# A change to a kernel

A Trainium2 kernel in raw Bass. Each change is traced through the code before it is run; then its result is given, and at the end why.

## The inputs

From the reference program:

~~~python
D_MODEL = 2048
BATCH = 1
SEQ = 512
DEPTH = 2
W_CONV = D_MODEL // 2
HEAD_DIM = 64
N_Q_HEADS = (D_MODEL // 2) // HEAD_DIM
N_KV_HEADS = N_Q_HEADS // 4
GQA_GROUP = N_Q_HEADS // N_KV_HEADS
W_ATT = N_Q_HEADS * HEAD_DIM
W_KV = N_KV_HEADS * HEAD_DIM
W_MIX = W_CONV + W_ATT
IN_SPLITS = [W_CONV, W_CONV, W_CONV, W_ATT, W_KV, W_KV, W_ATT]
W_IN = sum(IN_SPLITS)
CONV_WIDTH = 31
CONV_PAD = CONV_WIDTH // 2
WINDOW = 128
BLK = 128
NUM_BUCKETS = 32
MAX_DISTANCE = 128
PLE_DIM = 256
EPS = 1e-6
NEG = -1e30
DEPTH_2 = 1
N_MIXERS = 3
NORM_EPS = 1e-6
NEG_INF = -1e30
TINY = 1e-30
Q_BLOCK = 128
N_BUCKETS = 32
BUCKET_MAX_DIST = 2048
N_BIAS_HEADS = 16
LRU_WIDTH = D_MODEL
LRU_BLOCKS = 8
LRU_BLOCK_W = LRU_WIDTH // LRU_BLOCKS
CONV_W = 4
LRU_C = 8.0
DIL_PATTERNS = ((128, 1), (512, 4), (2048, 16))
N_DIL = len(DIL_PATTERNS)
DIL_HEADS = 16
DIL_HEAD_DIM = 64
DIL_WIDTH = DIL_HEADS * DIL_HEAD_DIM
DIL_IN_COLS = N_DIL * 3 * DIL_WIDTH + DIL_WIDTH
NSA_HEADS = 16
WIN = 512
def setup_inputs(seed=0):
    out = dict(first_inputs(seed))
    for name, value in second_inputs(seed + 1).items():
        if name != "x":
            out[name + "_2"] = value
    return out
def setup_inputs(seed=0):
    import zlib
    import numpy as np
    out = dict(_drawn_inputs(seed))
    spreads = {}
    factors = {'norm_g': 5.199,
     'conv_b': 3.633,
     'cln_g': 6.242,
     'cln_b': 6.936,
     'sink': 8.0,
     'pe_g': 15.867,
     'a_b_r_2': 40.429,
     'a_b_i_2': 8.0,
     'a_conv_b_2': 2.743}
    for name, (base, spread) in spreads.items():
        noise = np.random.default_rng([zlib.crc32(name.encode()), seed]).standard_normal(out[name].shape)
        drawn = base * np.exp(spread * noise) if base else spread * noise
        out[name] = jnp.asarray(drawn.astype(out[name].dtype))
    for name, factor in factors.items():
        out[name] = (out[name] * factor).astype(out[name].dtype)
    return out
~~~

## The kernel

This version passes the check below. Parts that the changes do not touch are left out, as marked.

~~~python
import concourse.bass as bass
from concourse import mybir
from contextlib import ExitStack, contextmanager
D = 2048
S = 512
P = 128
NT = D // P
DEPTH = 2
WC = D // 2
CT = WC // P
DH = 64
HQ, HKV, GQ = 16, 4, 4
TAPS = 31
MID = TAPS // 2
BLK = 128
NB = S // BLK
PK = 2
TAPS2 = 4
EPS = 1e-6
NEG = -1e30
LRU_C = 8.0
UT = 8
UW = UT * P
RING = 4
WARM = 4
LOW_PARTS = 4
A_U, KV_U, Z_U, OUT_U, PE_U, PG_U = 48, 8, 32, 32, 4, 32
# ... lines 28 to 33 left out
LAYER_U = PG0 + PG_U
GROUPS = 8
GROUP_U = 5
# ... lines 37 to 42 left out
UNITS = WG0 + 32
N_KV, N_Z, N_OUT, N_PG, LAYER_N = 24, 28, 44, 60, 76
NB0 = DEPTH * LAYER_N
PAIRS = HQ // 2 * NB
BLOCKS = (1, 2, 0, 3)
Z_STEPS = 3 * CT + 1
Z_CUTS = [0, 8] + [8 + 31 * t + k for t in range(CT) for k in (10, 20, 31)]
UNITS_AT = [[u for u in range(Z_U) if Z_CUTS[s] <= u * UT + UT - 1 < Z_CUTS[s + 1]] for s in range(Z_STEPS)]
assert Z_CUTS[-1] == Z_U * UT
V_PEG, V_CB, V_LG, V_LB, V_SINK, V_CW = 0, 16, 24, 32, 40, 56
LV_W = V_CW + CT * TAPS
W_FG, W_PRE, W_POST, W_CB, W_BR, W_BI, W_LAM, W_CW = (16 * i for i in range(8))
W_NORM = W_CW + NT * TAPS2
V2_W = W_NORM + (DEPTH + 1) * NT
A_STEPS = TAPS + 4
LAYER_STEPS = CT * A_STEPS + 200
class Steps:
    def __init__(self, eng, sem):
        self.eng, self.sem, self.base, self.n = eng, sem, 0, 0
    def did(self, ins):
        ins.then_inc(self.sem, 1)
        self.n += 1
    def settle(self, back=0):
        self.eng.wait_ge(self.sem, self.base + (self.n - back))
    @contextmanager
    def loop(self, lo, hi, per):
        base, n = self.base, self.n
        with self.eng.Fori(lo, hi) as i:
            self.base, self.n = base + (i * per + (n - lo * per) if per else n), 0
            yield i
            assert self.n == per, (self.n, per)
        self.base, self.n = base, n + per * (hi - lo)
def keys_of(b):
    lo = max(0, b - 1)
    return lo, min(NB, b + 2) - lo
def queries_of(kb):
    lo, n = keys_of(kb)
    return (0, 2, 5, 8)[kb], lo, n
def build(nc, x, pin, lvec, vec2, relb, onehot, band, eye, w, out):
    F, R32 = mybir.dt.float32, mybir.dt.float32r
    ACT, ALU = mybir.ActivationFunctionType, mybir.AluOpType
    ctx = ExitStack()
    with ctx:
        def sb(name, cols, dt=F):
            return ctx.enter_context(nc.sbuf_tensor(name, [P, cols], dt))
        def sem(name):
            return ctx.enter_context(nc.semaphore(name))
        def tl(buf, t):
            return buf[:, bass.ds(t * S, S)]
        H = sb("H", NT * S)
        AR = 0
        PT = 2
        VT, KT, QT = 4, 6, 8
        XC = 8
        XH = sb("XH", NT * S, R32)
        XL = sb("XL", NT * S, R32)
        raw = sb("raw", RING * UW)
        WH = sb("WH", RING * UW, R32)
        WL = sb("WL", RING * UW, R32)
        Y = sb("Y", NT * S)
        a2 = sb("a2", 6 * S)
        T = sb("T", 6 * S)
        acc = sb("acc", S)
        rs = sb("rs", S)
        ident = sb("ident", P)
# ... lines 108 to 112 left out
        eps = sb("eps", 1)
        praw = a2[:, 0:PK * S]
        XCH0, XCL0, XCH1, XCL1 = (nc.alloc_sbuf_tensor_at(n, [P, 2 * S], R32, offset=nc.lookup_mloc(H).addr + (XC + 2 * i) * S * 4)
                                  for i, n in enumerate(("XCH0", "XCL0", "XCH1", "XCL1")))
        XCH, XCL = (XCH0, XCH1), (XCL0, XCL1)
        PH, PL = (nc.alloc_sbuf_tensor_at(n, [P, PK * S], R32, offset=nc.lookup_mloc(a2).addr + (1 + i) * PK * S * 4)
                  for i, n in enumerate(("PH", "PL")))
        SPLIT = nc.alloc_sbuf_tensor_at("SPLIT", [P, 2 * S], R32, offset=nc.lookup_mloc(T).addr + 4 * S * 4)
        banks = [ctx.enter_context(nc.psum_tensor(n, [P, S], F))
                 for n in ("acc0", "acc1", "att", "stat", "sc0", "sc1", "tr0", "tr1")]
        G, VB, N, SC, TR = banks[0:2], banks[2], banks[3], banks[4:6], banks[6:8]
        FOUR = banks[4:8]
        OUT_BANKS = (FOUR[0], FOUR[1], G[0], G[1])
        TRIO = (G[0], G[1], SC[0])
        QUAD = (G[0], G[1], SC[0], SC[1])
        E_BANKS = (SC[0], SC[1], G[0], G[1])
        def e_tile(t):
            return tl(T, 2 + t) if t < 4 else tl(a2, t - 4) if t < 6 else tl(Y, t - 6)
        NEAR = slice(BLK - 1, 3 * BLK)
        X_LEAD, BESIDE = 5, 3
        def sum_part(k, low):
            if k >= 4 * DEPTH:
                return tl(PL if low else PH, k - 4 * DEPTH)
            return tl(SPLIT, low)
        def whole_sum(k):
            return tl(T, 4) if k == 4 * DEPTH + 1 else acc[:, :]
        X_PARTS = ((0, 1), (1, 2), (2, 4), (4, 6), (6, 8), (8, 10), (10, 12), (12, 16))
        TX = [H[:, 0:10 * BLK], nc.alloc_sbuf_tensor_at("TX1", [P, 10 * BLK], F, offset=nc.lookup_mloc(Y).addr + 15 * S * 4)[:, :]]
        assert nc.lookup_mloc(a2).addr == nc.lookup_mloc(Y).addr + NT * S * 4
        def pbuf(b, hh):
            if b in (1, 2):
                c = (10 + 3 * hh if b == 1 else 6 + 3 * hh) * BLK
                return (H if b == 1 else a2)[:, c:c + 3 * BLK]
            if b == 3 and hh:
                return acc[:, 0:2 * BLK]
            c = (18 + 2 * hh if b == 0 else 22) * BLK
            return a2[:, c:c + 2 * BLK]
        def turned(kb, hh):
            o, _, n = queries_of(kb)
            return TX[hh][:, o * BLK:(o + n) * BLK]
        def turned_of(b, hh):
            lo, n = keys_of(b)
            o = queries_of(lo)[0] + b - queries_of(lo)[1]
            return TX[hh].rearrange("p (j q) -> p j q", q=BLK)[:, o:o + 2 * n - 1:2, :]
        def sbank(b, hh):
            if b in (1, 2):
                return (SC, (VB, N))[b - 1][hh][:, 0:3 * BLK]
            c = 0 if b == 0 else 2 * BLK
            return TR[hh][:, c:c + 2 * BLK]
        h_spill = nc.dram_tensor("h_spill", [P, NT * S], F).ap()
        line_dram = nc.dram_tensor("bias_line", [HQ, S], F)
        bias_dram = nc.dram_tensor("bias_band", [HQ, P, 3 * BLK], F).ap()
        raw_in = [sem(f"raw_in{s}") for s in range(RING)]
        wh_ready = sem("wh_ready")
        wl_ready = sem("wl_ready")
        w_used = sem("w_used")
        x_in = [sem(f"x_in{c}") for c in range(8)]
        lead_in = [sem(f"lead_in{s}") for s in range(2)]
        lead_high = sem("lead_high")
        lead_low = sem("lead_low")
        warm = sem("warm")
        h_in = [sem(f"h_in{c}") for c in range(4)]
        h_out = [sem(f"h_out{c}") for c in range(4)]
        vec2_in = sem("vec2_in")
        ident_in = sem("ident_in")
        relb_in = sem("relb_in")
        lv_in = sem("lv_in")
        line_out = sem("line_out")
        bias_in = sem("bias_in")
        p_in = sem("p_in")
        out_sent = sem("out_sent")
        tile_out = sem("tile_out")
# ... lines 185 to 215 left out
        probs_ready = sem("probs_ready")
        tr_done = sem("tr_done")
        pt_ready = sem("pt_ready")
# ... lines 219 to 247 left out
        def _(sp):
            def load(v, s):
                sp.dma_start(raw[:, s * UW:(s + 1) * UW],
                             w[bass.ds(v, 1)].rearrange("a p n -> (a p) n")).then_inc(raw_in[s], 16)
            def units(first, lo, hi, order=(0, 1, 2, 3)):
                with sp.Fori(0, (hi - lo) // RING) as i:
                    for s in range(RING):
                        sp.wait_ge(wl_ready, first + (i * RING + (lo + s + 1)))
                        load(first + (i * RING + (lo + order[s] + RING)), s)
            def pair_units(first, lo, hi):
                units(first, lo, hi, (0, 2, 1, 3))
            def gate_order(g):
                return (0, 1, 2, 3, 4) if g == 0 else (1, 0, 2, 3, 4)
            def h_dma(c, store, first=False):
                part = slice(c * 4 * S, (c + 1) * 4 * S)
                if store:
                    sp.dma_start(h_spill[:, part], H[:, part]).then_inc(h_out[c], 16)
                else:
                    sp.dma_start(H[:, part], x[:, part] if first else h_spill[:, part]).then_inc(h_in[c], 16)
            def load_bias(t):
                c = 3 * S
                sp.dma_start(a2[:, c:c + 6 * BLK].rearrange("p (g k) -> p g k", g=2),
                             bias_dram[2 * t:2 * t + 2].rearrange("g q k -> q g k")).then_inc(bias_in, 16)
            def load_x(c):
                part = slice(X_PARTS[c][0] * S, X_PARTS[c][1] * S)
                sp.dma_start(H[:, part], x[:, part]).then_inc(x_in[c], 16)
            def load_half(v, s, h, done):
                sp.dma_start(raw[:, s * UW + h * UW // 2:s * UW + (h + 1) * UW // 2],
                             w[v][:, h * UW // 2:(h + 1) * UW // 2]).then_inc(done, 16)
# ... lines 277 to 293 left out
            sp.dma_start(lv[:, :], lvec[0]).then_inc(lv_in, 16)
            sp.dma_start(ident[:, :], eye).then_inc(ident_in, 16)
            for s in range(RING):
                sp.wait_ge(wl_ready, s + 1)
                load(RING + s, s)
            for ly in range(DEPTH):
# ... lines 300 to 304 left out
                if ly == 0:
                    sp.wait_ge(line_ready, 1)
                    sp.dma_start(line_dram.ap(), T[0:HQ, 2 * S:3 * S]).then_inc(line_out, 16)
                    sp.wait_ge(line_out, 16)
                    sp.dma_start(bias_dram, bass.AP(line_dram, P - 1, [[S, HQ], [-1, P], [1, 3 * BLK]])).then_inc(line_out, 16)
                units(u0, 8, 12)
                sp.wait_ge(line_out, 32)
                load_bias(0)
                units(u0, 12, Z0 + NB)
                for t in range(1, CT):
                    sp.wait_ge(scores_taken, ly * (2 * PAIRS) + 2 * NB * t)
                    load_bias(t)
                    if t < CT - 1:
# ... lines 318 to 326 left out
                sp.wait_ge(pv_done, ly * CT + CT)
                sp.dma_start(praw, pin[bass.ds(ly, 1)].rearrange("a p n -> (a p) n")).then_inc(p_in, 16)
                pair_units(u0, OUT0 + 8, PE0 - RING)
                units(u0, PE0 - RING, PG0 + 12)
# ... lines 331 to 365 left out
            def lows(lo, hi):
                with pool.Fori(lo // RING, hi // RING) as i:
                    for s in range(RING):
                        pool.wait_ge(wh_ready, i * RING + (s + 1))
                        for k in range(LOW_PARTS):
                            c = slice(s * UW + k * UW // LOW_PARTS, s * UW + (k + 1) * UW // LOW_PARTS)
                            part = pool.tensor_tensor(WL[:, c], raw[:, c], WH[:, c].bitcast(F), ALU.subtract)
                        part.then_inc(wl_ready, 1)
            def low_part(s, k):
                c = slice(s * UW + k * UW // LOW_PARTS, s * UW + (k + 1) * UW // LOW_PARTS)
                return pool.tensor_tensor(WL[:, c], raw[:, c], WH[:, c].bitcast(F), ALU.subtract)
# ... lines 377 to 391 left out
        def _(act):
            def high(s):
                c = slice(s * UW, (s + 1) * UW)
                act.activation(WH[:, c], raw[:, c], ACT.Copy).then_inc(wh_ready, 1)
            def prep(first, v):
                act.wait_ge(raw_in[v % RING], first * (16 // RING) + 16 * (v // RING + 2))
                act.wait_ge(w_used, first + (v + 1))
                high(v % RING)
            def prep_loop(first, lo, n, i, per):
                act.wait_ge(raw_in[n % RING], first * (16 // RING) + (i * (16 * per // RING) + 16 * ((lo + n) // RING + 2)))
                act.wait_ge(w_used, first + (i * per + (lo + n + 1)))
                high(n % RING)
            def preps(first, lo, hi):
                with act.Fori(0, (hi - lo) // RING) as i:
                    for s in range(RING):
                        prep_loop(first, lo, s, i, RING)
            def xhigh(t, src, scale=1.0):
                act.activation(tl(XH, t), src, ACT.Copy, scale=scale).then_inc(xh_ready, 1)
            def root(dst, count, mean):
                act.wait_ge(stat_done, count)
                act.activation(dst, N[:, :], ACT.Sqrt, bias=eps[:, 0:1], scale=mean).then_inc(root_ready, 1)
            def split_high(k):
                act.activation(sum_part(k, 0), whole_sum(k), ACT.Copy).then_inc(sum_high, 1)
            def norm_col(n, t):
                return v2[:, bass.ds(n * NT + (W_NORM + t), 1)]
# ... lines 417 to 419 left out
            def half_high(s, h):
                c = slice(s * UW + h * UW // 2, s * UW + (h + 1) * UW // 2)
                act.wait_ge(raw_in[s] if h else lead_in[s], 16)
                act.activation(WH[:, c], raw[:, c], ACT.Copy).then_inc(wh_ready if h else lead_high, 1)
            half_high(0, 0)
            act.wait_ge(vec2_in, 16)
            def first_square(t):
                if t >= 3:
                    act.wait_ge(hsum_ready, t - 2)
                act.activation(tl(T, 3 + t % 3), tl(H, t), ACT.Square).then_inc(hsq_ready, 1)
            def first_high(s):
                act.wait_ge(raw_in[s], 16)
                high(s)
# ... lines 433 to 453 left out
            for ly in range(DEPTH):
                u0 = ly * LAYER_U
                n0 = ly * LAYER_N
                def glu_tanh(i, h):
                    act.wait_ge(tile_out, n0 + (i * 6 + (3 * h + 1 + 2)))
                    act.activation(tl(T, h), tl(T, h), ACT.Tanh).then_inc(glu_th, 1)
                def channel(i, h):
                    for k in range(6):
                        prep_loop(u0, A0, 6 * h + k, i, 12)
                        if k == 2:
                            glu_tanh(i, h)
# ... lines 465 to 484 left out
                    if t >= 2:
                        act.wait_ge(vsum_ready, ly * CT + (t - 1))
                    act.activation(tl(T, t % 2), tl(Y, t), ACT.Square).then_inc(ysq_ready, 1)
                    if t in (3, 7):
                        prep(u0, KV0 + 4 + t // 4)
                act.wait_ge(vsum_ready, ly * CT + CT)
                split_high(4 * ly + 2)
                prep(u0, KV0 + 6)
                root(tl(T, 4), ly * 4 + 3, 1.0 / WC)
                prep(u0, KV0 + 7)
                def values_out(j):
                    act.wait_ge(vtr_done, ly * 2 + (j + 1))
                    act.activation(H[:, VT * S:(VT + 2) * S].rearrange("p (t c) -> p t c", t=NB)[:, :, j * P:(j + 1) * P],
                                   TR[j][:, :].rearrange("p (t c) -> p t c", t=NB), ACT.Copy).then_inc(v_ready, 1)
                def exps(t):
                    st = sm[:, 24 * (t % 2):24 * (t % 2) + 24]
                    for c, b in enumerate(BLOCKS):
                        for hh in range(2):
                            k = 4 * hh + c
                            act.wait_ge(scores_taken, ly * (2 * PAIRS) + (2 * NB * t + 2 * c + hh + 1))
                            act.activation(pbuf(b, hh), pbuf(b, hh), ACT.Exp, scale=-1.0, bias=st[:, k:k + 1],
                                           accum_out=st[:, 8 + k:9 + k])
                    for hh in range(2):
                        sink = act.activation(st[:, 16 + 4 * hh:20 + 4 * hh], st[:, 4 * hh:4 * hh + 4], ACT.Exp,
                                              bias=der[:, 2 * t + hh:2 * t + hh + 1])
                    sink.then_inc(exp_done, 1)
                def probs_out(t):
                    base = ly * (2 * PAIRS) + 2 * NB * t
                    for hh in range(2):
                        for b in (0, 3):
                            act.wait_ge(tr_done, base + 2 * hh + 2)
                            act.activation(turned_of(b, hh), sbank(b, hh).rearrange("p (k q) -> p k q", q=BLK),
                                           ACT.Copy).then_inc(pt_ready, 1)
                    for b in (1, 2):
                        for hh in range(2):
                            act.wait_ge(tr_done, base + (2 * b + hh + 3))
                            act.activation(turned_of(b, hh), sbank(b, hh).rearrange("p (k q) -> p k q", q=BLK),
                                           ACT.Copy).then_inc(pt_ready, 1)
                values_out(0)
                values_out(1)
                for n, ended in enumerate(UNITS_AT):
                    for u in ended:
                        if u < Z_U - 1:
                            prep(u0, Z0 + u)
                        if u % 2 == 1:
                            j = u // 2
                            act.wait_ge(tile_out, n0 + (N_Z + j + 1 + 2))
                            act.activation(tl(T, 2 + j % 2), tl(T, j % 2), ACT.Tanh).then_inc(z_th, 1)
                        elif u // 2 < CT:
                            act.wait_ge(ln_ready, ly * CT + (u // 2 + 1))
                            act.activation(tl(T, 5), tl(Y, u // 2), ACT.Tanh).then_inc(ln_th, 1)
                        if u == Z_U - 2:
                            act.wait_ge(y_ready, ly * NT + CT)
                            for t in range(CT):
                                xhigh(t, tl(Y, t))
                    if n % 3 == 0 and n // 3 < CT:
                        exps(n // 3)
                    elif n % 3 == 2:
                        probs_out(n // 3)
                prep(u0, OUT0 - 1)
                for t in range(CT, NT):
                    act.wait_ge(y_ready, ly * NT + (t + 1))
                    xhigh(t, tl(Y, t))
                preps(u0, OUT0, OUT0 + 16)
                act.wait_ge(p_in, ly * 16 + 16)
                act.activation(PH[:, :], praw, ACT.Copy).then_inc(ph_ready, 1)
                preps(u0, OUT0 + 16, PE0)
                for t in range(NT):
                    if t % 4 == 3:
                        prep(u0, PE0 + t // 4)
                    else:
                        act.wait_ge(e_done, ly * 12 + (t // 4 * 3 + t % 4 + 1))
                    act.activation(tl(Y, t), FOUR[t % 4][:, :], ACT.Copy, scale=0.5).then_inc(e_out, 1)
                    if t == 0:
                        act.wait_ge(tile_out, n0 + (N_PG + 2))
# ... lines 560 to 572 left out
                def gate(t):
                    act.wait_ge(tile_out, n0 + (N_PG + t + 1 + 2))
                    act.activation(tl(T, t % 2), tl(T, t % 2), ACT.Tanh).then_inc(g_th, 1)
                def square(t):
                    act.wait_ge(h_ready, ly * NT + (t + 1))
                    act.wait_ge(hsum_ready, ly * NT + (NT + t - 1))
                    act.activation(tl(T, 2 + t % 2), tl(H, t), ACT.Square).then_inc(hsq_ready, 1)
                    if ly == DEPTH - 1:
                        if t:
                            act.wait_ge(fsum_ready, t)
                        act.activation(tl(T, 5), tl(H, t), ACT.Square,
                                       scale=v2[:, W_FG + t:W_FG + t + 1]).then_inc(fsq_ready, 1)
# ... lines 585 to 604 left out
            def xc_high(g):
                for m in range(2):
                    act.wait_ge(xc_ready, 2 * g + m + 1)
                    act.activation(tl(XCH[g % 2], m), tl(Y, 2 * g + m), ACT.Copy).then_inc(xch_ready, 1)
            act.wait_ge(hsum_ready, DEPTH * NT + NT)
            split_high(4 * DEPTH)
# ... lines 611 to 629 left out
                def gate_tanh(m):
                    act.wait_ge(tile_out, NB0 + 16 + 2 * g + m + 1 + 2)
                    act.activation(tl(T, 2 + m), tl(T, m), ACT.Tanh).then_inc(gt_th, 1)
# ... lines 633 to 669 left out
            def osquares(lo, hi):
                with act.Fori(lo, hi) as i:
                    for j in range(2):
                        prep_loop(B0, WO0 - B0, 2 * j, i, 4)
                        prep_loop(B0, WO0 - B0, 2 * j + 1, i, 4)
                        act.wait_ge(tile_out, i * 2 + (NB0 + 32 + j + 1))
                        act.activation(tl(T, j), G[j][:, :], ACT.Square).then_inc(osq_ready, 1)
            for k in range(3):
                prep(B0, WO0 - B0 + k)
            for j in range(2):
                if j:
                    prep(B0, WO0 - B0 + 3)
                act.wait_ge(tile_out, NB0 + 32)
                act.activation(tl(T, j), SC[j][:, :], ACT.Square).then_inc(osq_ready, 1)
            osquares(1, 4)
            act.wait_ge(p_in, DEPTH * 16 + 16)
            act.activation(PH[:, :], praw, ACT.Copy).then_inc(ph_ready, 1)
            osquares(4, 8)
            def e_evict(t):
                if t % 4 == 3:
                    prep(B0, WP0 - B0 + t // 4)
                else:
                    act.wait_ge(e_done, DEPTH * 12 + (t // 4 * 3 + t % 4 + 1))
                if t == 4:
                    act.wait_ge(pl_ready, DEPTH + 1)
                if t >= 6:
                    act.wait_ge(h2_ready, t - 5)
                act.activation(e_tile(t), E_BANKS[t % 4][:, :], ACT.Copy, scale=0.5).then_inc(e_out, 1)
            def h2_high(t):
                act.wait_ge(h2_ready, t + 1)
                if t % 2 == 0:
                    xhigh(t, TR[t // 2 % 2][:, :])
                    act.activation(tl(H, t), TR[t // 2 % 2][:, :], ACT.Copy).then_inc(h_copied, 1)
                else:
                    xhigh(t, tl(H, t))
# ... lines 705 to 708 left out
            for t in range(NT):
                h2_high(t)
                for k in (2 * t + 3, 2 * t + 4):
                    if k < NT:
                        e_evict(k)
            def wgate(first, j, i=0):
                act.wait_ge(tile_out, i * 2 + (NB0 + 48 + first + j + 1 + 2))
                act.activation(tl(T, j), tl(T, j), ACT.Tanh).then_inc(wg_th, 1)
            for k in range(3):
# ... lines 718 to 732 left out
        def _(dve):
            chain = Steps(dve, dve_chain)
            did, settle = chain.did, chain.settle
            def col(v, c):
                return v[:, bass.ds(c, 1)]
            def stt(out_, in0, scalar, in1, op0, op1):
                return dve.scalar_tensor_tensor(out_, in0, scalar, in1, op0, op1)
            def xlow(t, src, count, scale=1.0):
                dve.wait_ge(xh_ready, count)
                stt(tl(XL, t), src, scale, tl(XH, t).bitcast(F), ALU.mult, ALU.subtract).then_inc(xl_ready, 1)
            def split_low(k):
                dve.wait_ge(sum_high, k + 1)
                dve.tensor_tensor(sum_part(k, 1), whole_sum(k), sum_part(k, 0).bitcast(F), ALU.subtract).then_inc(sum_low, 1)
            def inv_rms(dst, count):
                dve.wait_ge(root_ready, count)
                did(dve.reciprocal(dst, dst))
# ... lines 749 to 756 left out
            def first_sum(t):
                dve.wait_ge(hsq_ready, t + 1)
                part = sums2[t % 2]
                if t < 2:
                    dve.tensor_copy(part[:, :], tl(T, 3 + t % 3)).then_inc(hsum_ready, 1)
                elif t < NT - 1:
                    dve.wait_ge(hsum_ready, t - 1)
                    dve.tensor_tensor(part[:, :], part[:, :], tl(T, 3 + t % 3), ALU.add).then_inc(hsum_ready, 1)
                else:
                    dve.wait_ge(hsum_ready, t - 1)
                    did(dve.tensor_tensor(rs[:, :], part[:, :], tl(T, 3 + t % 3), ALU.add))
# ... lines 768 to 775 left out
            dve.wait_ge(hsum_ready, NT - 1)
            dve.tensor_tensor(acc[:, :], VB[:, :], rs[:, :], ALU.add).then_inc(hsum_ready, 1)
            dve.wait_ge(norm_ready, 1)
            for ly in range(DEPTH):
# ... lines 780 to 782 left out
                def taken(n):
                    dve.wait_ge(w_used, u0 + n)
# ... lines 785 to 793 left out
                did(dve.memset(VB[:, :], 0.0))
                def channels(i, first):
                    for h in range(2):
                        t = i * 2 + h
# ... lines 798 to 866 left out
                def values(j):
                    taken(KV0 + 4 + 2 * j + 2)
                    dve.tensor_tensor(tl(H, PT + j), G[j][:, :], rs[:, :], ALU.mult).then_inc(tile_out, 1)
# ... lines 870 to 875 left out
                def ln(t):
                    settle()
                    did(stt(tl(Y, t), tl(Y, t), lv[:, V_LG + t:V_LG + t + 1], tl(T, 4), ALU.mult, ALU.mult))
                    settle()
                    dve.tensor_scalar(tl(Y, t), tl(Y, t), lv[:, V_LB + t:V_LB + t + 1], 0.5, ALU.add,
                                      ALU.mult).then_inc(ln_ready, 1)
                def swish(t):
                    dve.wait_ge(ln_th, ly * CT + (t + 1))
                    did(stt(tl(Y, t), tl(T, 5), 1.0, tl(Y, t), ALU.add, ALU.mult))
                def scores(t):
                    st = sm[:, 24 * (t % 2):24 * (t % 2) + 24]
                    dve.wait_ge(bias_in, ly * (16 * CT) + 16 * (t + 1))
                    for c, b in enumerate(BLOCKS):
                        n = keys_of(b)[1] * BLK
                        for hh in range(2):
                            k = 4 * hh + c
                            h = V_SINK + 2 * t + hh
                            off = 3 * S + hh * 3 * BLK + (BLK if b == 0 else 0)
                            dve.wait_ge(scores_done, ly * (2 * PAIRS) + (2 * NB * t + (2 * c + 2 if c < 2 else 2 * NB)))
                            dve.tensor_tensor_reduce(pbuf(b, hh), sbank(b, hh), a2[:, off:off + n], 1.0,
                                                     lv[:, h:h + 1], ALU.add, ALU.min, st[:, k:k + 1]).then_inc(scores_taken, 1)
# ... lines 897 to 913 left out
                def att_out(t):
                    dve.wait_ge(pv_done, ly * CT + (t + 1))
                    dve.tensor_copy(tl(H, QT + t), TR[0][:, :]).then_inc(att_ready, 1)
                def silu(j):
                    dve.wait_ge(z_th, ly * NT + (j + 1))
                    did(stt(tl(T, j % 2), tl(T, 2 + j % 2), 1.0, tl(T, j % 2), ALU.add, ALU.mult))
                    if j >= CT:
                        dve.wait_ge(att_ready, ly * CT + (j - CT + 1))
                    settle()
                    dve.tensor_tensor(tl(Y, j), tl(Y, j) if j < CT else tl(H, QT + j - CT), tl(T, j % 2),
                                      ALU.mult).then_inc(y_ready, 1)
# ... lines 925 to 950 left out
                def add_out(i, j):
                    t = i * 4 + j
                    for c in range(4):
                        dve.wait_ge(h_in[c], ly * 16 + 16)
                    taken(i * 8 + (OUT0 + j // 2 * 4 + 3 + j % 2))
                    dve.tensor_tensor(tl(H, t), tl(H, t), OUT_BANKS[j][:, :], ALU.add).then_inc(tile_out, 1)
# ... lines 957 to 977 left out
                def halve(t):
                    taken(PG0 + 2 * t + 2)
                    dve.tensor_scalar(tl(T, t % 2), QUAD[t % 4][:, :], 0.5, None, ALU.mult).then_inc(tile_out, 1)
                def scaled(t):
                    if t:
                        dve.wait_ge(h_ready, ly * NT + t)
                    did(stt(es[:, :], tl(Y, t), lv[:, V_PEG + t:V_PEG + t + 1], ers[:, :], ALU.mult, ALU.mult))
                def gated(t):
                    dve.wait_ge(g_th, ly * NT + (t + 1))
                    settle()
                    did(stt(es[:, :], tl(T, t % 2), 1.0, es[:, :], ALU.add, ALU.mult))
                    settle()
                    dve.tensor_tensor(tl(H, t), tl(H, t), es[:, :], ALU.add).then_inc(h_ready, 1)
# ... lines 991 to 1006 left out
                def next_low(t):
                    xlow(t, tl(H, t), x0 + (3 * NT + t + 1), col(v2, ly * NT + (W_NORM + NT + t)))
# ... lines 1009 to 1072 left out
            def xc_low(g):
                for m in range(2):
                    dve.wait_ge(xch_ready, 2 * g + m + 1)
                    dve.tensor_tensor(tl(XCL[g % 2], m), tl(Y, 2 * g + m), tl(XCH[g % 2], m).bitcast(F),
                                      ALU.subtract).then_inc(xcl_ready, 1)
# ... lines 1078 to 1094 left out
            TERMS = 9
# ... lines 1096 to 1114 left out
                def halved(m):
                    dve.wait_ge(w_used, u + (3 if m == 0 else 5))
                    stt(tl(T, m), G[m][:, :], 0.5, rs[:, :], ALU.mult, ALU.mult).then_inc(tile_out, 1)
                def silu(m):
                    dve.wait_ge(gt_th, 2 * g + m + 1)
                    did(stt(tl(T, 2 + m), tl(T, 2 + m), 1.0, tl(T, m), ALU.add, ALU.mult))
                def gate_scan(m):
                    dve.tensor_tensor(y(m), ti(m), tl(T, 2 + m), ALU.mult).then_inc(y2_ready, 1)
# ... lines 1123 to 1154 left out
            for t in range(UT, NT):
                xlow(t, tl(Y, t), xb + NT + t + 1)
            def otile(t, j, bank, first=False, last=False, wait_all=True):
                for c in range(4) if wait_all else (0,):
                    dve.wait_ge(h_in[c], DEPTH * 16 + 16)
                did(stt(tl(H, t), tl(H, t), col(v2, t + W_FG), rs1, ALU.mult, ALU.mult))
                dve.wait_ge(osq_ready, t + 1)
                if first:
                    dve.tensor_copy(VB[:, :], tl(T, j)).then_inc(osum_ready, 1)
                else:
                    dst = acc if last else VB
                    dve.tensor_tensor(dst[:, :], VB[:, :], tl(T, j), ALU.add).then_inc(osum_ready, 1)
                dve.tensor_scalar(tl(Y, t), bank[:, :], col(v2, t + W_POST), None, ALU.mult).then_inc(tile_out, 1)
                dve.wait_ge(osum_ready, t + 1)
            def oloop(lo, hi):
                with chain.loop(lo, hi, 2) as i:
                    for j in range(2):
                        otile(i * 2 + j, j, G[j])
            for j in range(2):
                otile(j, j, SC[j], first=j == 0, wait_all=False)
            oloop(1, 4)
            dve.wait_ge(ph_ready, DEPTH + 1)
# ... lines 1177 to 1181 left out
            LAG = 3
            def h2_low(t):
                if t % 2 == 0:
                    dve.wait_ge(h_copied, t // 2 + 1)
                xlow(t, TR[t // 2 % 2][:, :] if t % 2 == 0 else tl(H, t), xb + 2 * NT + t + 1)
            for t in range(NT):
# ... lines 1188 to 1196 left out
                dst = TR[t // 2 % 2][:, :] if t % 2 == 0 else tl(H, t)
                dve.tensor_tensor(dst, VB[:, :], tl(Y, t), ALU.add).then_inc(h2_ready, 1)
            for t in range(NT - LAG, NT):
                h2_low(t)
# ... lines 1201 to 1206 left out
            settle()
            def wtile(t, j, bank, used, e):
                did(dve.tensor_tensor(tl(H, t), tl(H, t), N[:, :], ALU.mult))
                dve.wait_ge(w_used, used)
                stt(tl(T, j), bank[:, :], 0.5, rs[:, :], ALU.mult, ALU.mult).then_inc(tile_out, 1)
                dve.wait_ge(wg_th, t + 1)
                did(stt(tl(T, j), tl(T, j), 1.0, e, ALU.add, ALU.mult))
                settle()
                dve.tensor_tensor(tl(H, t), tl(H, t), tl(T, j), ALU.add).then_inc(o_ready, 1)
# ... lines 1216 to 1234 left out
        def _(pe):
            def three(bank, s, wt, xh, xl, first, last):
                c = slice(s * UW + wt * P, s * UW + (wt + 1) * P)
                pe.matmul(bank, WH[:, c], xh, start=first, stop=False)
                pe.matmul(bank, WH[:, c], xl, start=False, stop=False)
                return pe.matmul(bank, WL[:, c], xh, start=False, stop=last)
            def unit(u, s, half, bank, x_first=None):
                pe.wait_ge(wl_ready, u + 1)
                for k in range(UT):
                    kt = half * UT + k
                    if x_first is not None:
                        pe.wait_ge(xl_ready, x_first + (kt + 1))
                    last = three(bank[:, :], s, k, tl(XH, kt), tl(XL, kt), kt == 0, kt == NT - 1)
                last.then_inc(w_used, 1)
            def pair_unit(u, s, half, two, x_first):
                pe.wait_ge(wl_ready, u + 2)
                for k in range(UT):
# ... lines 1252 to 1262 left out
                    for b in range(2):
                        low = pe.matmul(two[b][:, :], WH[:, cols[b]], tl(XL, kt), start=False, stop=final)
                        if k == UT - 1:
                            low.then_inc(w_used, 1)
            def tile(n, u, s, bank, x_first=None):
                pe.wait_ge(tile_out, n + 1)
                unit(u, s, 0, bank, x_first)
                unit(u + 1, s + 1, 1, bank, x_first)
            def two_tiles(n, u, x_first):
                tile(n, u, 0, G[0], x_first)
                tile(n + 1, u + 2, 2, G[1])
            def tiles(n, u, x_first, count, lo=0):
                with pe.Fori(lo, count // 2) as i:
                    two_tiles(n + i * 2, u + i * 4, x_first)
            def quad_tile(n, u, j, x_first=None):
                pe.wait_ge(tile_out, n + (j - 1))
                unit(u + 2 * j, 2 * j % RING, 0, QUAD[j], x_first)
                unit(u + (2 * j + 1), (2 * j + 1) % RING, 1, QUAD[j], x_first)
            def quads(n, u, lo, hi=NT // 4):
                with pe.Fori(lo, hi) as i:
                    for j in range(4):
                        quad_tile(n + i * 4, u + i * 8, j)
            def whole_stat():
                pe.matmul(N[:, :], ones[:, :].bitcast(F), acc[:, :], start=True, stop=True).then_inc(stat_done, 1)
            def stat(k, to=N):
                pe.wait_ge(sum_low, k + 1)
                pe.matmul(to[:, :], ones[:, :], sum_part(k, 0), start=True, stop=False)
                pe.matmul(to[:, :], ones[:, :], sum_part(k, 1), start=False, stop=True).then_inc(stat_done, 1)
            pe.wait_ge(warm, 1)
            for _ in range(WARM):
                pe.matmul(TR[1][:, :], tl(Y, 0)[:, 0:P], tl(Y, 0), start=True, stop=True)
            def embed(first, n, sums, to=FOUR):
                for t in range(NT):
                    j, c = t // 4, t % 4
                    if c == 0:
                        pe.wait_ge(wl_ready, first + (j + 1))
                    if t >= 4:
                        pe.wait_ge(e_out, n * NT + (t - 3))
                    elif sums is not None and t >= 2:
                        pe.wait_ge(tile_out, NB0 + 48 + t - 1)
                    for k in range(PK):
                        last = three(to[c][:, :], j, PK * c + k, tl(PH, k), tl(PL, k), k == 0, k == PK - 1)
                    last.then_inc(e_done if c < 3 else w_used, 1)
                    if t == 1 and sums is not None:
                        pe.wait_ge(osum_ready, sums)
                        whole_stat()
            def lead_pair(half):
                for k in range(UT):
# ... lines 1311 to 1329 left out
                    for b in range(2):
                        last = pe.matmul(G[b][:, :], WH[:, cols[b]], tl(XL, kt), start=False, stop=final)
                        if k == UT - 1:
                            last.then_inc(w_used, 1)
            for ly in range(DEPTH):
                u0 = ly * LAYER_U
                n0 = ly * LAYER_N
                x0 = ly * (3 * NT)
                def a_tile(n, u, k, fresh=False):
                    if not fresh:
                        pe.wait_ge(tile_out, n)
                    unit(u, 2 * k % RING, 0, TRIO[k % 3])
                    unit(u + 1, (2 * k + 1) % RING, 1, TRIO[k % 3])
# ... lines 1343 to 1352 left out
                if ly == 0:
# ... lines 1354 to 1356 left out
                    pe.wait_ge(relb_in, 48)
                    pe.matmul(TR[0][0:HQ, NEAR], T[0:32, 2 * S:2 * S + HQ], T[0:32, NEAR], start=True, stop=True).then_inc(line_mm, 1)
                    unit(6, 2, 0, TR[1])
                    unit(7, 3, 1, TR[1])
# ... lines 1361 to 1371 left out
                    pe.wait_ge(tile_out, n0 + (N_KV + k + 1))
                    unit(u, 2 * k % RING, 0, G[k % 2])
                    if k == 3:
                        stat(4 * ly + 2)
                    unit(u + 1, (2 * k + 1) % RING, 1, G[k % 2])
                    if k == 1:
                        stat(4 * ly + 1)
                def turn_values():
                    pe.wait_ge(tile_out, n0 + (N_Z + 2))
                    for j in range(2):
                        for t in range(NB):
                            c = slice(t * P, (t + 1) * P)
                            last = pe.transpose(TR[j][:, c], tl(H, PT + j)[:, c], ident[:, :])
                        last.then_inc(vtr_done, 1)
                def scores(t):
                    for b in BLOCKS:
                        if b == 0 and t == 0:
                            pe.wait_ge(v_ready, ly * 2 + 2)
                        elif b == 0:
                            pe.wait_ge(att_ready, ly * CT + t)
                        lo, nk = keys_of(b)
                        for hh in range(2):
                            r = slice(hh * DH, (hh + 1) * DH)
                            pe.matmul(sbank(b, hh), tl(H, QT + t)[r, b * BLK:(b + 1) * BLK],
                                      tl(H, KT + t // GQ)[r, lo * BLK:(lo + nk) * BLK],
                                      start=True, stop=True).then_inc(scores_done, 1)
                def turn(t):
                    base = ly * (2 * PAIRS) + 2 * NB * t
                    for k, (b, hh) in enumerate(((0, 0), (3, 0), (0, 1), (3, 1), (1, 0), (1, 1), (2, 0), (2, 1))):
                        pe.wait_ge(probs_ready, base + k + 1)
                        for m in range(keys_of(b)[1]):
                            c = slice(m * BLK, (m + 1) * BLK)
                            last = pe.transpose(sbank(b, hh)[:, c], pbuf(b, hh)[:, c], ident[:, :])
                        last.then_inc(tr_done, 1)
                def values(t):
                    pe.wait_ge(pt_ready, ly * (2 * PAIRS) + 2 * NB * (t + 1))
                    for kb, b0, b1 in ((1, 0, 3), (2, 3, 4), (2, 1, 3), (0, 0, 2), (3, 2, 4)):
                        lo = queries_of(kb)[1]
                        for hh in range(2):
                            v0 = VT * S + kb * 2 * P + (2 * (t // GQ) + hh) * DH
                            last = pe.matmul(TR[0][hh * DH:(hh + 1) * DH, b0 * BLK:b1 * BLK], H[:, v0:v0 + DH],
                                             turned(kb, hh)[:, (b0 - lo) * BLK:(b1 - lo) * BLK], start=kb == 1, stop=kb == 3)
                    last.then_inc(pv_done, 1)
                for n in range(Z_STEPS):
                    for kt in range(Z_CUTS[n], Z_CUTS[n + 1]):
                        v, k = kt // UT, kt % UT
                        if kt % NT == 0:
                            pe.wait_ge(tile_out, n0 + (N_Z + kt // NT + 1))
                        if k == 0:
                            pe.wait_ge(wl_ready, u0 + (Z0 + v + 1))
                        last = three(G[kt // NT % 2][:, :], v % RING, k, tl(XH, kt % NT), tl(XL, kt % NT),
                                     kt % NT == 0, kt % NT == NT - 1)
                        if k == UT - 1:
                            last.then_inc(w_used, 1)
                        if kt == 2:
                            turn_values()
                    if n % 3 == 0:
                        if n:
                            values(n // 3 - 1)
                        if n // 3 < CT:
                            scores(n // 3)
# ... lines 1433 to 1461 left out
            for g in range(GROUPS):
                u = RG0 + GROUP_U * g
                n = NB0 + 16 + 2 * g
                def gates(j):
                    if g == 0:
                        pe.wait_ge(tile_out, NB0 + 18)
                    else:
                        pe.wait_ge(ri_taken, 4 * g)
                    pe.wait_ge(wl_ready, u + j + 1)
                    pe.wait_ge(xcl_ready, 2 * g + 2)
                    for c in range(4):
                        for q in range(2):
                            last = three(FOUR[c][:, :], (u + j) % RING, 2 * c + q, tl(XCH[g % 2], q), tl(XCL[g % 2], q), q == 0, q == 1)
                    last.then_inc(w_used, 1)
                def half_tile(j, m, h):
                    if h == 0:
                        pe.wait_ge(tile_out, n + m + 1 - (2 if g == 0 else 0))
                    unit(u + j, (u + j) % RING, h, G[m])
# ... lines 1480 to 1506 left out
def units_of(a):
    k, n = a.shape
    return a.reshape(k // P, P, n // P, P).transpose(2, 1, 0, 3).reshape(n // P, P, 2, UW).transpose(0, 2, 1, 3).reshape(-1, P, UW)
def embed_units(a):
    return a.reshape(PK, P, 4, 4, P).transpose(2, 1, 3, 0, 4).reshape(4, P, UW)
def gate_units(r, i):
    import numpy as np
    both = np.stack([r, i], 1)
    return both.reshape(8, 2, 2, P, 2, P).transpose(0, 3, 1, 4, 2, 5).reshape(8, P, UW)
def heads(a, axis):
    import numpy as np
    shape = list(a.shape)
    b = np.moveaxis(a, axis, 0).reshape(2, 2, GQ, DH, -1).swapaxes(1, 2).reshape(shape[axis], -1)
    return np.moveaxis(b.reshape([shape[axis]] + shape[:axis] + shape[axis + 1:]), 0, axis)
def pairs(a):
    return a.reshape(*a.shape[:-1], 2, 2, GQ).swapaxes(-1, -2).reshape(a.shape)
def columns(a):
    return a.reshape(-1, P).T
def wide(a):
    return a.T.reshape(-1, P, a.shape[0]).transpose(1, 0, 2).reshape(P, -1)
def distance_tables():
    import numpy as np
    buckets, far = 32, 128
# ... lines 1530 to 1541 left out
def kernel(**inputs):
# ... lines 1543 to 1583 left out
    args = [nc.dram_tensor(f"in_{k}", v.shape, mybir.dt.float32, kind="ExternalInput").ap() for k, v in arrays.items()]
    out = nc.dram_tensor("out", (P, NT * S), mybir.dt.float32, kind="ExternalOutput").ap()
# ... lines 1586 to 1590 left out
~~~

## The check

Each version is built for the chip and then run in the instruction-level simulator with its race detector on. The run must end, and the outputs must be finite and agree with the reference within bounds. A version can fail by a data race, a semaphore race, a deadlock, NaN or inf, wrong values, a read of memory that it has not written, or a refusal by the build. The simulator fills memory that was never written with NaN and refuses most reads of bytes that still belong to an earlier tile.

## Change 1, to the kernel above

~~~diff
--- before.py
+++ after.py
@@ -75,6 +75,12 @@
 def keys_of(b):
     lo = max(0, b - 1)
     return lo, min(NB, b + 2) - lo
+HB = BLK // 2
+TURN_EDGE = [[(b, hh, m) for b in (0, 3) for m in range(2)] for hh in range(2)]
+TURN_MID = [[[(b, hh, m) for m in range(3)] for hh in range(2)] for b in (1, 2)]
+TURN_ORDER = (TURN_EDGE[0] + TURN_EDGE[1] + TURN_MID[0][0] + TURN_MID[0][1] + TURN_MID[1][0] + TURN_MID[1][1],
+              TURN_MID[1][0] + TURN_MID[1][1] + TURN_EDGE[0] + TURN_EDGE[1] + TURN_MID[0][0] + TURN_MID[0][1])
+TURN_ENDS = (9, 13, 16, 19)
 def queries_of(kb):
     lo, n = keys_of(kb)
     return (0, 2, 5, 8)[kb], lo, n
@@ -509,15 +515,15 @@
                                               bias=der[:, 2 * t + hh:2 * t + hh + 1])
                     sink.then_inc(exp_done, 1)
                 def probs_out(t):
-                    base = ly * (2 * PAIRS) + 2 * NB * t
+                    base = (ly * CT + t) * len(TURN_ENDS)
                     for hh in range(2):
                         for b in (0, 3):
-                            act.wait_ge(tr_done, base + 2 * hh + 2)
+                            act.wait_ge(tr_done, base + hh + 1)
                             act.activation(turned_of(b, hh), sbank(b, hh).rearrange("p (k q) -> p k q", q=BLK),
                                            ACT.Copy).then_inc(pt_ready, 1)
-                    for b in (1, 2):
-                        for hh in range(2):
-                            act.wait_ge(tr_done, base + (2 * b + hh + 3))
+                    for hh in range(2):
+                        for b in (1, 2):
+                            act.wait_ge(tr_done, base + hh + 3)
                             act.activation(turned_of(b, hh), sbank(b, hh).rearrange("p (k q) -> p k q", q=BLK),
                                            ACT.Copy).then_inc(pt_ready, 1)
                 values_out(0)
@@ -1396,13 +1402,14 @@
                                       tl(H, KT + t // GQ)[r, lo * BLK:(lo + nk) * BLK],
                                       start=True, stop=True).then_inc(scores_done, 1)
                 def turn(t):
-                    base = ly * (2 * PAIRS) + 2 * NB * t
-                    for k, (b, hh) in enumerate(((0, 0), (3, 0), (0, 1), (3, 1), (1, 0), (1, 1), (2, 0), (2, 1))):
-                        pe.wait_ge(probs_ready, base + k + 1)
-                        for m in range(keys_of(b)[1]):
-                            c = slice(m * BLK, (m + 1) * BLK)
-                            last = pe.transpose(sbank(b, hh)[:, c], pbuf(b, hh)[:, c], ident[:, :])
-                        last.then_inc(tr_done, 1)
+                    pe.wait_ge(probs_ready, (ly * CT + t + 1) * 2 * NB)
+                    for n, both in enumerate(zip(*TURN_ORDER)):
+                        for r, (b, hh, m) in enumerate(both):
+                            rows = slice(r * HB, (r + 1) * HB)
+                            c = slice(m * BLK + r * HB, m * BLK + (r + 1) * HB)
+                            last = pe.transpose(sbank(b, hh)[:, c], pbuf(b, hh)[rows, m * BLK:(m + 1) * BLK], ident[rows, rows])
+                        if n in TURN_ENDS:
+                            last.then_inc(tr_done, 1)
                 def values(t):
                     pe.wait_ge(pt_ready, ly * (2 * PAIRS) + 2 * NB * (t + 1))
                     for kb, b0, b1 in ((1, 0, 3), (2, 3, 4), (2, 1, 3), (0, 0, 2), (3, 2, 4)):
~~~

### Trace

1. The diff in order.
   - Module level adds HB = 64, TURN_EDGE, TURN_MID, TURN_ORDER (two lists of (b, hh, m)) and TURN_ENDS = (9, 13, 16, 19).
   - `probs_out` changes the counts waited on `tr_done` and swaps the middle loops to hh outside, b inside. Banks read: TR, SC, VB, N. Destinations: TX[0], TX[1].
   - `turn` replaces eight waits on `probs_ready` by one, cuts each 128-row transpose into two 64-row ones (partitions 0-63 and 64-127 of pbuf and ident), and increments `tr_done` four times per t.

2. Lengths of the lists. One TURN_EDGE[hh] has 2 b times 2 m = 4 entries; one TURN_MID entry has 3. Each order has 4+4+3+3+3+3 = 20, so `zip` drops nothing. n runs 0..19, and 19 is in TURN_ENDS. Edge blocks have keys_of(0)[1] = 2 and keys_of(3)[1] = 2; blocks 1 and 2 have 3. Every (b, hh, m) of the old loops appears once for r = 0 and once for r = 1.

3. Values. The old transpose put query q, key block m at bank column m*128+q. The new one reads `pbuf(b, hh)[rows, m * BLK:(m + 1) * BLK]`, shape [64,128], with `ident[rows, rows]`, shape [64,64]. The output is [128,64] at columns m*128 + r*64. For r = 1, m = 2 this is columns 320..383, queries 64..127. `ident[64:128, 64:128]` is a diagonal block of the identity, so it is itself an identity. Both operands start at partition 0 or at 64, which are legal row tile positions, and the output starts at partition 0. Two halves of 64 cover all 128 columns of a block, so `probs_out` reads no column left from the scores.

4. Banks by n, from `sbank`.
   - r = 0: 0-3 TR0, 4-7 TR1, 8-10 SC0, 11-13 SC1, 14-16 VB, 17-19 N.
   - r = 1: 0-2 VB, 3-5 N, 6-9 TR0, 10-13 TR1, 14-16 SC0, 17-19 SC1.
   No n has the same bank on both sides. Neighbours across a boundary also differ: r = 1 at n = 5 is N, r = 0 at n = 6 is TR1; r = 1 at n = 13 is TR1, r = 0 at n = 14 is VB.

5. Does `tr_done` cover what ACT reads? After n = 9, TR0 has r = 0 (0-3) and r = 1 (6-9): `base + hh + 1` with hh = 0 reads TR0. After n = 13, TR1 has 4-7 and 10-13: base+2. After n = 16, SC0 has 8-10 and 14-16, and VB has 0-2 and 14-16: base+3 reads b = 1 and b = 2 with hh = 0, which are SC0 and VB. After n = 19, SC1 and N are complete: base+4. The increment sits on the r = 1 instruction, while at n = 16 the last VB write is the r = 0 one just before it. The Trainium skill's TensorE page says concurrent matmuls complete in program order and that one increment on the last is sound, so the VB write is covered.

6. Does PE write a bank while ACT reads it? After base+1 the remaining n = 10..19 touch SC0, TR1, SC1, VB and N, not TR0. After base+2, n = 14..19 touch VB, SC0, N, SC1, not TR1. After base+3, n = 17..19 touch N and SC1 while ACT reads SC0 and VB. Nothing is shared.

7. Counts. `tr_done` gains 4 per t and 32 per layer. base = (ly*8+t)*4: t = 0, ly = 0 gives waits 1..4; t = 3 gives 13..16; ly = 1, t = 7 gives base 60 and last wait 64 = 2*8*4. The printed waits on `tr_done` are all in `probs_out`. `probs_ready`: (ly*8+t+1)*8 is 8 for the first, and 128 for ly = 1, t = 7. The old last wait was 64+56+8 = 128. The DVE lines that increment it are among those left out; the old code already needed all eight before its last transpose.

8. Can the single early wait make a cycle? The old order also waited for all eight of this t before `turn` ended. The new wait would only close a cycle if the DVE needed a `tr_done` or `pt_ready` of the same t to finish its probabilities. Before, PE could give some of them first. pbuf ranges are disjoint (H 10..15, a2 6..11 and 18..23 in blocks of 128, acc), and those of TX are H 0..9 and Y tile 15 plus a2 0..5, so the data gives no need for such a wait. The DVE lines of that part are left out; nothing printed shows a cycle.

9. Writes at n = 0 go to VB by r = 1 at once. The scores of b = 2 must have been read by DVE: all eight probabilities come from pbufs filled by the `tensor_tensor_reduce` that reads them, and the wait covers them.

10. Row tiles in one bank. Rows 0-63 and 64-127 are different row tiles, and the PSUM page warns that two TensorE writes from different row tiles into one bank × quadrant at once collide and software must keep them apart. The closest pair: TR0 last by r = 0 at n = 3, first by r = 1 at n = 6. Between them in issue order are n = 3 r = 1, both of n = 4, both of n = 5, and n = 6 r = 0. Instructions of row tile 0 share those array rows, so n = 4 streams behind n = 3, then n = 5, then n = 6. The TensorE page gives starts and ends in program order, so r = 1 at n = 6 starts no earlier than r = 0 at n = 6, with n = 4 and 5 streamed in between. The two writes do not overlap. Other gaps: TR1 7 to 10 (again 3), SC0 10 to 14, SC1 13 to 17, VB 2 to 14, N 5 to 17. No semaphore orders these pairs; the order rests on the TensorE queue alone. A detector that asks for a wait between row tiles would object here.

11. Neighbours of `turn` on PE. The Z matmuls use G and all 128 rows, so no bank is shared. The following `values(t)` waits `pt_ready` for all eight copies before it writes TR0, which covers the swapped ACT order too. `scores(t+1)` follows it, so SC, VB and N have been read. `pt_ready` still gains eight per t.

12. Accumulation bits. These transposes only overwrite; nothing accumulates across the halves, and clearing the bits of a bank leaves data alone. TR0 in `values` begins again with start at kb = 1, over query columns 0..383; block 3 then starts at kb = 2 on cleared bits, which the last `start` there leaves as before.

13. Weighing. Shapes, coverage, counts and ACT reads agree. The riskiest new access is row tile 1 writing TR0 at n = 6 after row tile 0 at n = 3; the staggered TURN_ORDER with in-order matmuls closes it physically. The remaining doubt is a detector that does not accept queue order across row tiles, which would be a data race. The forecast is a pass, with B as the alternative.

Verdict before the run: it passes the check (chance of passing: 69 in 100).

### Result

The version failed with a data race.

~~~text
PsumBankConflict: PSUM bank conflict (core 0): PE WRITE(tr0) and the earlier PE WRITE(tr0) both use PSUM bank 6, partitions 0-31, and nothing orders them: the earlier instruction is PE instruction #1462 and engine PE is only synchronized with PE instructions through #1419. PSUM collision: two Tensor Engine matmuls from different row tiles (stationary operands at SBUF partitions 0 and 64, tiling mode 64x128) write the same PSUM bank quadrant (partitions 0-127 and 0-127) without ordering. The PE array runs different row tiles of one tiling mode concurrently; on trn2 this is NRT error 1004 (PSUM_COLLISION) at 4 or more fp32 columns per matmul and silently wrong sums at 1-2 columns.
Prior Instruction I-10659 :  PE Matmult out=[dt.float32@tr0_set+384:[[512, 128], [1, 64]]] in=[dt.float32@ident_set:[[128, 64], [1, 64]], dt.float32@a2_set+2944:[[3072, 64], [1, 128]]] start_tensor_calc=True stop_tensor_calc=True is_transpose=True tile_size=(64, 128) tile_position=(0, 0) 
Current Instruction I-10666 :  PE Matmult out=[dt.float32@tr0_set+64:[[512, 128], [1, 64]]] in=[dt.float32@ident_set+8256:[[128, 64], [1, 64]], dt.float32@a2_set+198912:[[3072, 64], [1, 128]]] start_tensor_calc=True stop_tensor_calc=True is_transpose=True tile_size=(64, 128) tile_position=(64, 0) 
~~~

## Trying a fix

Step 10 found it: `tr0_set+384` is r = 0 at n = 3, `tr0_set+64` is r = 1 at n = 6, and PE is synchronized only through #1419. TR1, SC0, SC1, VB and N share the slip. PE must wait on its own `tr_done` between row tiles.

~~~diff
--- before.py
+++ after.py
@@ -81,5 +81,5 @@
 TURN_ORDER = (TURN_EDGE[0] + TURN_EDGE[1] + TURN_MID[0][0] + TURN_MID[0][1] + TURN_MID[1][0] + TURN_MID[1][1],
               TURN_MID[1][0] + TURN_MID[1][1] + TURN_EDGE[0] + TURN_EDGE[1] + TURN_MID[0][0] + TURN_MID[0][1])
-TURN_ENDS = (9, 13, 16, 19)
+TURN_ENDS = (5, 9, 13, 16, 19)
 def queries_of(kb):
     lo, n = keys_of(kb)
@@ -519,10 +519,10 @@
                     for hh in range(2):
                         for b in (0, 3):
-                            act.wait_ge(tr_done, base + hh + 1)
+                            act.wait_ge(tr_done, base + hh + 2)
                             act.activation(turned_of(b, hh), sbank(b, hh).rearrange("p (k q) -> p k q", q=BLK),
                                            ACT.Copy).then_inc(pt_ready, 1)
                     for hh in range(2):
                         for b in (1, 2):
-                            act.wait_ge(tr_done, base + hh + 3)
+                            act.wait_ge(tr_done, base + hh + 4)
                             act.activation(turned_of(b, hh), sbank(b, hh).rearrange("p (k q) -> p k q", q=BLK),
                                            ACT.Copy).then_inc(pt_ready, 1)
@@ -1403,6 +1403,9 @@
                                       start=True, stop=True).then_inc(scores_done, 1)
                 def turn(t):
+                    base = (ly * CT + t) * len(TURN_ENDS)
                     pe.wait_ge(probs_ready, (ly * CT + t + 1) * 2 * NB)
                     for n, both in enumerate(zip(*TURN_ORDER)):
+                        if n - 1 in TURN_ENDS:
+                            pe.wait_ge(tr_done, base + TURN_ENDS.index(n - 1) + 1)
                         for r, (b, hh, m) in enumerate(both):
                             rows = slice(r * HB, (r + 1) * HB)
~~~

PE waits before n = 6, 10, 14 and 17, so each bank's first row tile has finished before the second writes: TR0 by 3, TR1 by 7, SC0 by 10, SC1 by 13, VB by 2, N by 5. Each wait needs only transposes already issued. `tr_done` now gains five per t, and the ACT counts shift by one. A left-out wait on `tr_done` is the remaining risk; a pass is likely. Chance of passing: 86 in 100.

The patched version passed the check.

The run confirms that the four `tr_done` waits in `turn` and the shifted ACT counts pass together; no part ran alone, and the patched version was not run on a chip. The patch cures the fault and keeps the split. It gives up overlap at four boundaries, waiting for slightly more than the banks need: n = 5 where TR0 needs n = 3. By the list of banks the wait before n = 17 is spare, since the one before n = 14 already covers SC1 by 13 and N by 5; a version without it was not run. "PE must wait" is too strong: a bank per row tile would serve.

## Why change 1 failed

The rule comes from the message and the Trainium skill's PSUM page: two TensorE writes from different row tiles of one tiling mode must not meet in one bank × quadrant, and software must synchronise them. The check does not accept queue order between two such writes. Before the change each transpose in `turn` read all 128 partitions, so no bank there was shared by two row tiles.

Whether a chip collides is unclear and not run. The PSUM page requires synchronisation, while the TensorE page reports starts and ends in program order, and here six transposes lie between the two.

The trace in hindsight. Step 10 found the pair and gave the warning that software must synchronise, then closed it with "The two writes do not overlap". That took in-order starts and ends, with transposes in between, for the required synchronisation, unchecked.

The printed `turn` shows one `pe.wait_ge(probs_ready, ...)` before the loop and none inside, enough to call the pair unordered. Step 10 even said such a detector "would object here", yet step 13 ranked that second and repeated, without support, that the order "closes it physically". Step 4 tested only equal n and neighbouring n, which is weaker than the rule.

The counts in steps 2, 4 and 7 stand on recount. Step 5's in-order completion serves one semaphore increment, and the patched version relies on it so, with PE itself waiting; it does not by itself let two row tiles share a bank.

To carry over. When a 128-row transpose or matmul is split into row tiles, list for every PSUM bank × quadrant which row tiles write it, and where two of one tiling mode share it, give each its own bank or quadrant or put a real wait between them. Staggering them in TensorE's queue does not count as ordering for this check.
